# A change to a kernel

A Trainium2 kernel in raw Bass. Each change is traced through the code before it is run; then its result is given, and at the end why.

## The inputs

From the reference program:

~~~python
D_MODEL = 1024
BATCH = 1
SEQ = 1024
DEPTH = 2
GRID_W = 64
N_META = 16
EPS = 1e-6
ATTN_HEADS = 8
ATTN_KV_HEADS = 2
HEAD_DIM = 128
KV_REP = ATTN_HEADS // ATTN_KV_HEADS
ROPE_AXIS_DIM = HEAD_DIM // 2
ROPE_THETA = 10000.0
Q_BLOCK = 128
ATTN_WIDTH = ATTN_HEADS * HEAD_DIM
KV_WIDTH = ATTN_KV_HEADS * HEAD_DIM
S5_WIDTH = D_MODEL
S5_GROUP = 16
S5_GROUPS = S5_WIDTH // S5_GROUP
S5_STATE = 64
EVEN_IN_WIDTH = 2 * ATTN_WIDTH + 2 * KV_WIDTH + 2 * S5_WIDTH
EVEN_SPLITS = (ATTN_WIDTH, ATTN_WIDTH + KV_WIDTH, ATTN_WIDTH + 2 * KV_WIDTH,
               2 * ATTN_WIDTH + 2 * KV_WIDTH, 2 * ATTN_WIDTH + 2 * KV_WIDTH + S5_WIDTH)
MLSTM_WIDTH = 2 * D_MODEL
MLSTM_HEADS = 8
MLSTM_HEAD_V = MLSTM_WIDTH // MLSTM_HEADS
MLSTM_HEAD_QK = MLSTM_HEAD_V // 2
CONV_W = 5
CHUNK = 64
PAD_FRONT = CHUNK - N_META
NEG_BIG = -1e9
N_EVEN = (DEPTH + 1) // 2
N_ODD = DEPTH // 2
kernel_name = 'hybrid_attn_s5_mlstm_encoder'
~~~

The reference program's inputs, by name, type and shape:

~~~text
x: float32 [1, 1024, 1024]
meta_tokens: float32 [16, 1024]
norm_pre: float32 [2, 1024]
norm_post: float32 [2, 1024]
w_in_even: float32 [1, 1024, 4608]
q_norm: float32 [1, 128]
k_norm: float32 [1, 128]
ssm_a_re: float32 [1, 2, 64, 64]
ssm_a_im: float32 [1, 2, 64, 64]
ssm_log_dt: float32 [1, 2, 64]
ssm_b_re: float32 [1, 2, 64, 64, 16]
ssm_b_im: float32 [1, 2, 64, 64, 16]
ssm_c_re: float32 [1, 2, 64, 16, 64]
ssm_c_im: float32 [1, 2, 64, 16, 64]
ssm_d: float32 [1, 1024]
w_glu: float32 [1, 1024, 1024]
b_glu: float32 [1, 1024]
w_out_even: float32 [1, 2048, 1024]
w_in_odd: float32 [1, 1024, 4096]
conv_w: float32 [1, 5, 2048]
conv_b: float32 [1, 2048]
w_q: float32 [1, 8, 256, 128]
w_k: float32 [1, 8, 256, 128]
w_v: float32 [1, 8, 256, 256]
w_igate: float32 [1, 2, 2048, 8]
b_igate: float32 [1, 2, 8]
w_fgate: float32 [1, 2, 2048, 8]
b_fgate: float32 [1, 2, 8]
w_ogate: float32 [1, 2048, 2048]
b_ogate: float32 [1, 2048]
head_norm: float32 [1, 2048]
mlstm_skip: float32 [1, 2048]
w_out_odd: float32 [1, 2048, 1024]
~~~

## The kernel

This version passes the check below. Parts that the changes do not touch are left out, as marked.

~~~python
from contextlib import ExitStack, contextmanager
import math
import numpy as np
import concourse.bass as bass
from concourse import mybir
D = 1024
L = 1040
META = 16
P = 128
KC = D // P
HEADS, KV, HD = 8, 2, 128
G, GP, NS = 64, 16, 64
# ... lines 13 to 16 left out
MH, MV, MK = 8, 256, 128
CONV = 5
GRID_W = 64
EPS = 1e-6
# ... lines 21 to 27 left out
PIECES = [(0, 264), (264, 512), (776, 264)]
# ... lines 29 to 41 left out
class Signal:
    def __init__(self, sem, per=1, credit=0):
        self.sem, self.per, self.credit = sem, per, credit
    def start(self, eng):
        eng.sem_inc(self.sem, self.credit)
    def wait(self, eng, i, k):
        eng.wait_ge(self.sem, i * self.per + (k + self.credit))
class Steps:
    def __init__(self, eng, sem):
        self.eng, self.sem, self.n, self.base = eng, sem, 0, 0
# ... lines 52 to 56 left out
    def free(self, instruction):
        instruction.then_inc(self.sem, 1)
        self.n += 1
        return instruction
    @contextmanager
    def loop(self, count, per):
        before = self.n
# ... lines 64 to 68 left out
def trunk(nc, a, out):
    outer = ExitStack()
    Stage.finished = []
    with outer:
        top = Stage(nc, outer)
# ... lines 74 to 76 left out
        d = dict(
# ... lines 78 to 80 left out
            sz=dram("sz", 2 * KC, P, L), cz=dram("cz", 2 * KC, P, L), qk=dram("qk", MH, 2, P, L),
# ... lines 82 to 99 left out
        sz_stored, cz_stored = ([low.sem(f"{n}_stored{b}") for b in range(2)] for n in ("sz", "cz"))
# ... lines 101 to 127 left out
        with ExitStack() as with_h:
            sh = Stage(nc, with_h)
            h = [sh.sb(n, [P, KC, L], F32R) for n in ("h_hi", "h_lo")]
            units, count = odd_units()
# ... lines 132 to 150 left out
class Stage:
    count = 0
# ... lines 153 to 155 left out
    def sb(self, name, shape, dtype=F32):
        Stage.count += 1
        return self.stack.enter_context(self.nc.sbuf_tensor(f"{name}_{Stage.count}", shape, dtype))
    def ps(self, name, columns):
        Stage.count += 1
        return self.stack.enter_context(self.nc.psum_tensor(f"{name}_{Stage.count}", [P, columns], F32))
    def sem(self, name):
        Stage.count += 1
        self.sems.append(self.nc.alloc_semaphore(f"{name}_{Stage.count}"))
        return self.sems[-1]
# ... lines 166 to 168 left out
def stage(nc):
    with ExitStack() as stack:
        s = Stage(nc, stack)
        yield s
        Stage.finished += s.sems
        if len(Stage.finished) > 100:
            nc.clear_and_free_semaphores(Stage.finished)
            nc.all_engine_barrier()
            Stage.finished = []
def rows_of(region):
    return region[:, PO:PO + L]
# ... lines 180 to 220 stand in the diff
    def __init__(self, nc, s, units, raw, loaded, tiles=None):
        assert units % 2 == 0
        self.nc, self.units = nc, units
        self.tiles = tiles or (KC,) * units
        self.raw, self.loaded = raw, loaded
# ... lines 226 to 229 left out
    def load(self, sp, i, u, source):
        self.split.wait(sp, i, 2 * (u - 1))
        half = self.tiles[u] // 2
        for part in range(2):
            tiles = slice(part * half, (part + 1) * half)
            sp.dma_start(self.raw[:, u % 2, tiles, :], source[:, tiles, :]).then_inc(self.loaded[u % 2][part], 16)
    def split_all(self, gp, turns, ones):
        self.split.start(gp)
        do = Steps(gp, self.steps)
        with do.loop(turns, 2 * self.units) as i:
            for u in range(self.units):
                b, half = u % 2, self.tiles[u] // 2
                for part in range(2):
                    gp.wait_ge(self.loaded[b][part], i * (8 * self.units) + 16 * (u // 2 + 1))
# ... lines 244 to 269 left out
    ROWS.append((sum(n for _, n in ROWS), _m))
# ... lines 271 to 273 left out
def load_rows(sp, a, dst, off, m, sem):
    if off < META:
        sp.dma_start(dst[0:META - off, :], a["meta_tokens"][off:META, :]).then_inc(sem, 16)
        sp.dma_start(dst[META - off:m, :], a["x"][0:off + m - META, :]).then_inc(sem, 16)
        return 32
    sp.dma_start(dst[0:m, :], a["x"][off - META:off - META + m, :]).then_inc(sem, 16)
    return 16
def project_rows(nc, a, d, c, w_out, cat, layer, tiles, given, stored, out=None, h=None, then=None, then_sums=None):
    HK, SL, HQ = KC, 3, 2
    NQ = HK // HQ
    NTL = len(tiles)
# ... lines 285 to 288 left out
    NORMS = 2 if more else 1
    with stage(nc) as s:
# ... lines 291 to 294 left out
        part = early = s.sb("part", [P, 2, D])
# ... lines 296 to 298 left out
        stat = s.sb("stat", [P, NTL, NORMS, 3])
# ... lines 300 to 313 left out
        made = s.sem("rows_made")
        scaled, turned = s.sem("rows_scaled"), s.sem("rows_turned")
# ... lines 316 to 323 left out
        with nc.Block() as block:
            @block.sync
            def _(sp):
# ... lines 327 to 337 left out
                for sem, count in given["ready"][0]:
                    sp.wait_ge(sem, count)
# ... lines 340 to 383 left out
                    sp.dma_start(early[0:m, b, :], d["part"][t, 0:m, :]).then_inc(tile_loaded[b], 16)
# ... lines 385 to 390 left out
                for t, (off, m) in enumerate(tiles):
                    sp.wait_ge(made, t + 1)
                    dst = d["res"][off:off + m, :] if more else out[off - META:off - META + m, :]
# ... lines 394 to 400 left out
            def _(gp):
                for at in range(2 * HK):
                    if at == HK // 2:
                        for sem, count in given["ready"][1]:
                            gp.wait_ge(sem, count)
                    gp.wait_ge(wh_done, at + 1)
                    for n in range(2):
                        cols = slice(n * 512, n * 512 + 512)
                        nc.gpsimd.tensor_tensor(w[1][:, at % HK, cols], wr[:, at % 2, cols],
                                                w[0][:, at % HK, cols].bitcast(F32), ALU.subtract).then_inc(wl_done, 1)
                if then:
                    for u in range(2):
                        for half in range(2):
                            then.split_half(gp, u, half, c["ones"])
# ... lines 415 to 605 left out
    at = 2 * G * GP
# ... lines 607 to 619 left out
def load_given(eng, a, given):
    loaded = given["loaded"]
    for r in range(2):
        rows = slice(r * NS, (r + 1) * NS)
        for q, part in enumerate(("re", "im")):
# ... lines 625 to 632 left out
        for q, part in enumerate(("re", "im")):
# ... lines 634 to 637 left out
def complex_table(eng, do, out, tmp, pw, x, sign, groups=GB):
# ... lines 639 to 649 left out
def s5_states(nc, c, d, t, gates_stored):
    with stage(nc) as s:
# ... lines 652 to 657 left out
        loaded = [s.sem(f"u_loaded{b}") for b in range(2)]
        tab_loaded = [s.sem(f"table_half{half}_loaded") for half in range(2)]
        built = s.flag("table_built")
        turned = s.flag("turned", per=4, credit=8)
# ... lines 662 to 668 left out
            def _(sp):
                for n in range(G // GB):
                    if n < EARLY:
                        if n:
                            for half in range(2):
                                sp.wait_ge(tab_loaded[half], 16 * n)
                        if n >= 2:
                            sp.wait_ge(turned.sem, turned.per * (n - 1) + turned.credit)
                        for half in range(2):
                            g = slice(half * GB // 2, (half + 1) * GB // 2)
                            sp.dma_start(table[:, n % 2, :, g].rearrange("p q g s f -> p q (g s f)"),
                                         d["tab_in"][n][:, :, half, :]).then_inc(tab_loaded[half], 16)
                    if n >= 2:
                        sp.wait_ge(loaded[n % 2], 16 * (n // 2))
                    g = slice(n * GB, (n + 1) * GB)
                    sp.dma_start(us[:, g, :], uv[:, g, :]).then_inc(loaded[n % 2], 16)
            @block.vector
            def _(dve):
                do = Steps(dve, steps)
                do.free(nc.vector.memset(t["Z"][:, 0, :, :], 0.0))
                with do.loop((G // GB - EARLY) // 2, 12) as i:
                    for b in range(2):
                        n = i * 2 + b + EARLY
                        turned.wait(dve, n, -4)
                        g = bass.ds(n * GB, GB)
                        do(complex_table(nc.vector, do, table[:, b], tmp,
                                         t["pw_in"][:, :, :, g].rearrange("p s q g -> p q s g"),
                                         t["B"][:, :, g, :], 1))
                        dve.sem_inc(built.sem, 1)
# ... lines 698 to 727 left out
            def _(act):
                copied.start(act)
                stored.start(act)
                for b in range(2):
                    act.wait_ge(gates_stored[b], 16 * HEADS)
                with act.Fori(0, G // GB // 2) as i:
                    for b in range(2):
                        nb = i * 2 + b
                        for m in range(4):
                            turned.wait(act, nb, m + 1)
                            summed.wait(act, nb, 2 * m + 2 - GB)
                            nc.scalar.activation(wl[:, 2 * m:2 * m + 2, :, :].rearrange("p g q m -> p (g q m)"),
                                                 tp[m % 2][:, :], ACT.Copy).then_inc(copied.sem, 1)
                        for g in range(GB):
                            summed.wait(act, nb, g + 1)
                            gg = bass.ds(nb * GB + g, 1)
                            nc.scalar.activation(
                                t["Z"][:, 1:CH + 1, :, gg].rearrange("p c q g -> p q (c g)"),
                                zp[g % 4][:, 0:2 * CH].rearrange("p (q c) -> p q c", q=2),
                                ACT.Copy).then_inc(stored.sem, 1)
def s5_scan(nc, gp, t, tmp, steps, turns):
    do = Steps(gp, steps)
# ... lines 750 to 765 left out
def s5_outputs(nc, a, c, d, t, vt, given, heads_stored):
    BACK = (T - 1) * GP
    K = 2 * BACK + GP
    HALF = GB // 2
    NB = G // GB
    with stage(nc) as s:
# ... lines 772 to 793 left out
        with nc.Block() as block:
# ... lines 795 to 845 left out
            def _(dve):
# ... lines 847 to 860 left out
                def lags(n):
                    for m in range(2):
# ... lines 863 to 865 left out
                        dst = kt[32 * (n % 2):32 * (n % 2) + GP, m * HALF:(m + 1) * HALF, :]
# ... lines 867 to 937 left out
            def _(gp):
                rows = slice(NS, P)
                gp.wait_ge(set_apart, 2)
                for b in range(2):
                    gp.wait_ge(heads_stored[b], 16 * HEADS)
                for n in range(NB):
                    if n >= 2:
                        gp.wait_ge(done, (n - 1) * GB)
                    for q in range(2):
                        ins = nc.gpsimd.tensor_copy(
                            rhs[rows, n % 2, :, q, ::-1],
                            t["Z"][rows, 0:CH, q, n * GB:(n + 1) * GB].rearrange("p c g -> p g c"))
                    ins.then_inc(gathered[1], 1)
            @block.scalar
            def _(act):
                def evict(n):
                    b = n % 2
                    if n >= 2:
                        act.wait_ge(y_stored[b], 16 * (n // 2))
                    for m in range(GB):
                        at = n * GB + m
                        act.wait_ge(done, at + 1)
                        nc.scalar.activation(ys[:, b, m, :], yp[at % 4][:, 0:CH],
                                             ACT.Gelu_apprx_tanh).then_inc(y_copied, 1)
                    act.wait_ge(y_copied, (n + 1) * GB)
                    act.dma_start(yv[:, n * GB:(n + 1) * GB, :], ys[:, b, :, :]).then_inc(y_stored[b], 16)
                act.wait_ge(lag_copied, 2)
                for j in range(1, T, 2):
                    off = (T - 1 - j) * GP
                    act.dma_start(toe[j * GP:(j + 1) * GP, 0, :, :], kt[0:GP, :, off:off + P]).then_inc(windowed[0], 16)
                for n in range(NB):
                    evict(n)
SCALE = HD ** -0.5
class UnitWeights:
    def __init__(self, nc, s, tiles, buffers=2):
# ... lines 973 to 975 left out
        self.loaded = [[s.sem(f"w_loaded{b}{part}") for part in range(2)] for b in range(2)]
        self.split, self.hi_done = s.sem("w_split"), s.sem("w_hi_done")
        self.piece_done = s.sem("piece_done")
    def load(self, sp, u, source):
        half = self.tiles[u] // 2
        for part in range(2):
# ... lines 982 to 984 left out
            sp.dma_start(self.raw[:, u % 2, tiles, :], source[:, tiles, :]).then_inc(self.loaded[u % 2][part], 16)
    def split_half(self, gp, u, part, ones):
        half = self.tiles[u] // 2
        gp.wait_ge(self.loaded[u % 2][part], 16 * (u // 2 + 1))
        if part == 0 and u >= self.buffers:
            gp.wait_ge(self.piece_done, len(PIECES) * (u - self.buffers + 1))
# ... lines 991 to 996 left out
    def step(self, pe, u, j, k, bank, x, first=True, last=True):
        kc, (off, n) = self.tiles[u], PIECES[j]
# ... lines 999 to 1007 left out
GATE_PARTS = [(0, 4, 0), (4, 8, 1), (8, 9, 0)]
# ... lines 1009 to 1016 left out
def front(nc, a, c, d, h, t, kr, vt, g_stored):
    NB, NTL, NP = 3, len(ROWS), len(PIECES)
    HALF = HD // 4
# ... lines 1020 to 1039 left out
    with stage(nc) as s:
# ... lines 1041 to 1051 left out
        flat_st = st[:, :, :, :].rearrange("p b s c -> p (b s c)")
        tabs = flat_st[:, 0:2 * HG * T * GP], more[:, :]
        ttmp = flat_st[:, 2 * HG * T * GP:4 * HG * T * GP].rearrange("p (q g s f) -> p q g s f", q=2, g=HG, s=T)
        stat = s.sb("stat", [P, NTL, 3])
# ... lines 1056 to 1066 left out
        pt = more[:, 0:8 * G].rearrange("p (q e g) -> p q e g", q=2, e=4)
        a0 = more[:, 8 * G:10 * G].rearrange("p (q g) -> p q g", q=2)
        reg = [s.ps(f"r{b}", 1536) for b in range(2)]
        bank = s.ps("bank0", 512), s.ps("bank1", 512)
        loaded = [s.sem(f"rows_loaded{b}") for b in range(NB)]
        gain_loaded = s.sem("gain_loaded")
        squared, rooted = s.sem("squares_summed"), s.sem("root_done")
        scaled, turned = s.sem("rows_scaled"), s.sem("rows_turned")
# ... lines 1075 to 1079 left out
        read = s.sem("piece_read")
        u_copied, u_stored = s.sem("u_copied"), [s.sem(f"u_stored{b}") for b in range(2)]
        gained, squares, swapped = s.sem("gained"), s.sem("q_squared"), s.sem("swapped")
        ss, root, normed = s.sem("squares_added"), s.sem("q_root_done"), s.sem("normed")
# ... lines 1084 to 1089 stand in the diff
        uv = d["u"].rearrange("s p g c -> g p s c")
        def reads(u, p):
            if u < 2:
                return read, made_at(u, p)
            if u in gate_at:
                return gated, NP * gate_at[u] + p + 1
            return read, NP * copies.index(u) + p + 1
        with nc.Block() as block:
            @block.sync
            def _(sp):
                def load_w(u):
                    kind, n = units[u]
                    col = base[kind] + n * P
                    weights.load(sp, u, win[:, :, col:col + P])
                def load_rows_of(n):
                    if n >= NB:
                        sp.wait_ge(scaled, n - NB + 1)
                    load_rows(sp, a, xt[:, n % NB, :], *ROWS[n], loaded[n % NB])
# ... lines 1108 to 1144 left out
            def _(gp):
                for u in range(len(units)):
                    for part in range(2):
                        if u == weights.buffers and part == 0:
                            gp.wait_ge(weights.piece_done, 2 * NP)
                        weights.split_half(gp, u, part, c["ones"])
            @block.tensor
            def _(pe):
                def turn(n):
                    m = ROWS[n][1]
                    pe.wait_ge(scaled, n + 1)
                    for k in range(KC):
# ... lines 1157 to 1161 left out
                        if k % 4 == 3:
                            ins.then_inc(turned, 1)
# ... lines 1164 to 1170 left out
                def add_squares(r, p):
# ... lines 1172 to 1184 left out
                    nc.tensor.matmul(bank[p % 2][:, 0:m], c["ones"][:, :], sq[:, off:off + m],
                                     start=True, stop=True).then_inc(ss, 1)
                def turn_values(n, part):
                    t0, t1, b = GATE_PARTS[part]
# ... lines 1189 to 1193 left out
                    for i in range(t0, t1):
                        off, m = KEYS[i]
                        last = nc.tensor.transpose(bank[b][0:m, (i - t0) * P:(i - t0 + 1) * P], vf[:, off:off + m],
                                                   c["ident"][:, :])
                    last.then_inc(v_turned, 1)
                def turn_c(n):
# ... lines 1200 to 1202 left out
                    else:
                        pe.wait_ge(c_copied, n)
                    for kk in range(4):
# ... lines 1206 to 1211 stand in the diff
                        step(*one)
                for n, one in enumerate(rest):
                    if n == 6:
                        pe.wait_ge(params, GIVEN_LOADS)
                        pe.wait_ge(lo_done, 2 * NTL)
                        for q in range(2):
                            nc.tensor.transpose(bank[0][:, q * G:(q + 1) * G], a_in[:, q, :], c["ident"][0:G, 0:G])
                        nc.tensor.transpose(bank[0][:, 2 * G:3 * G], d_rows[:, :, :].rearrange("g s p -> g (s p)"),
                                            c["ident"][0:G, 0:G]).then_inc(a_turned, 1)
# ... lines 1221 to 1232 left out
            def _(act):
                def split_h(n):
                    off, m = ROWS[n]
                    for b in range(2):
                        act.wait_ge(turned, 2 * n + b + 1)
# ... lines 1238 to 1240 left out
                def piece(u, p):
# ... lines 1242 to 1246 left out
                    if kind == "u":
                        if p == 0 and u >= 2:
                            act.wait_ge(u_stored[b], 16 * GB * (u // 2))
                        nc.scalar.activation(st[:, b, :, off // T:(off + m) // T].rearrange("p s c -> p c s"),
                                             src.rearrange("p (c s) -> p c s", s=T), ACT.Copy).then_inc(read, 1)
# ... lines 1252 to 1255 left out
                    elif kind in "kq":
# ... lines 1257 to 1262 left out
                        nc.scalar.activation(qg[:, off:off + m], src, ACT.Copy,
                                             scale=c["col"](kind + "_norm", 0)).then_inc(gained, 1)
# ... lines 1265 to 1267 left out
                        act.sem_inc(read, 1)
                    elif kind == "v":
# ... lines 1270 to 1275 left out
                        act.sem_inc(read, 1)
# ... lines 1277 to 1281 left out
                def roots(r, p):
# ... lines 1283 to 1286 left out
                    nc.scalar.activation(rs[:, off:off + m], bank[p % 2][:, 0:m], ACT.Sqrt, bias=c["eps"][:, :],
                                         scale=1.0 / HD).then_inc(root, 1)
                def values_out(n, part):
                    t0, t1, b = GATE_PARTS[part]
                    m = KEYS[t1 - 1][1]
                    act.wait_ge(v_turned, 3 * n + part + 1)
                    nc.scalar.activation(vt[0:m, t0:t1, n, 0:HD],
                                         bank[b][0:m, 0:(t1 - t0) * P].rearrange("p (t f) -> p t f", f=P),
                                         ACT.Copy).then_inc(v_out, 1)
                def finish(u):
# ... lines 1297 to 1302 left out
                        else:
                            act.dma_start(d["q"][n], resn).then_inc(n_stored, 16)
                    if u in gate_at:
                        g = gate_at[u]
# ... lines 1307 to 1312 stand in the diff
                        act.wait_ge(loaded[n % NB], sum(16 * (2 if ROWS[i][0] < META else 1)
                                                        for i in range(n % NB, n + 1, NB)))
                        nc.scalar.activation(sqr[0:m, :], xt[0:m, n % NB, :], ACT.Square,
                                             accum_out=stat[0:m, n, 0:1]).then_inc(squared, 1)
                        act.wait_ge(squared, n + 1)
                        nc.scalar.activation(stat[0:m, n, 1:2], stat[0:m, n, 0:1], ACT.Sqrt, bias=c["eps"][0:m, :],
# ... lines 1319 to 1324 stand in the diff
                    act.wait_ge(asked, 1 if n == 0 else 2)
                    nc.scalar.activation(x[:, dst, :], x[:, src, :], f, scale=scale).then_inc(answered, 1)
                for p in range(1, NP):
                    for u in range(2):
# ... lines 1329 to 1347 left out
            def _(dve):
                v = nc.vector
                do = Steps(dve, steps)
                def lower(n):
                    off, m = ROWS[n]
                    for b in range(2):
                        dve.wait_ge(hi_done, 2 * n + b + 1)
                        v.tensor_tensor(h[1][:, 4 * b:4 * b + 4, off:off + m],
# ... lines 1356 to 1361 stand in the diff
                        m = ROWS[n][1]
                        dve.wait_ge(rooted, n + 1)
                        do(v.reciprocal(stat[0:m, n, 2:3], stat[0:m, n, 1:2]))
                        if n >= 2:
                            dve.wait_ge(turned, 2 * n - 2)
                        v.scalar_tensor_tensor(y[0:m, n % 2, :], xt[0:m, n % NB, :], stat[0:m, n, 2:3], gain[0:m, :],
# ... lines 1368 to 1380 left out
                two(X(1), X(1), ROUND, ALU.add)
# ... lines 1382 to 1386 left out
                dve.sem_inc(asked, 1)
# ... lines 1388 to 1403 left out
                dve.sem_inc(asked, 1)
# ... lines 1405 to 1465 left out
                dve.sem_inc(tables_done, 1)
# ... lines 1467 to 1473 left out
                def normalise(u):
# ... lines 1475 to 1489 left out
                    dve.sem_inc(normed, 1)
                def gate(u):
                    g = gate_at[u]
                    for p, (off, m) in enumerate(PIECES):
                        dve.wait_ge(sig, NP * g + p + 1)
                        dst = resg[g % 2][:, off:off + m]
# ... lines 1496 to 1519 left out
def heads(nc, c, d, kr, vt, t, gates_stored, stored):
    REP = HEADS // KV
    NU, NB = 2 * HEADS, 3
    HEAD = [i + g * REP for i in range(REP) for g in range(KV)]
    WIDE = max(w for _, w, _, _ in PARTS)
# ... lines 1525 to 1531 left out
        at = (n + 2) * NT + (NT * (i + 1) - 1) // PARTS[n % 2][2]
# ... lines 1533 to 1542 left out
    with stage(nc) as s:
        qf = s.sb("q", [P, L])
        q = s.sb("q_hi", [P, L], F32R), s.sb("q_lo", [P, L], F32R)
        sb = s.sb("prob", [P, NB, NT, WIDE])
        top, peak = s.sb("top", [P, WIDE]), s.sb("peak", [P, 5])
# ... lines 1548 to 1550 left out
        reg = ([s.ps(f"long{b}", 1024) for b in range(2)], [s.ps(f"short{b}", 512) for b in range(2)])
# ... lines 1552 to 1596 left out
            def _(gp):
                s5_scan(nc, gp, t, scan_tmp, scan_steps, scan_turns)
# ... lines 1599 to 1798 left out
def s5_glu(nc, a, c, d, given, heads_stored, stored):
    with stage(nc) as s:
# ... lines 1801 to 1804 left out
        both = s.sb("gated_y", [P, 2, L])
        sg, gate, out = s.sb("sigmoid", [P, 2, L]), s.sb("gate", [P, 2, L]), s.sb("out", [P, 2, L])
        reg = [s.ps(f"r{b}", 1536) for b in range(2)]
# ... lines 1808 to 1816 left out
            def _(sp):
                for j in range(KC - 2, KC):
                    sp.wait_ge(given["y_stored"][j % 2], 16 * (KC // 2))
                    load_turned(sp, d, j, late[:, j % 2, :], yl[j])
                for i in range(KC // 2):
                    for b in range(2):
                        if i:
                            weights.load(sp, i, b, glu[:, :, i * 256 + b * P:i * 256 + (b + 1) * P])
                        gated.wait(sp, i, b - 1)
                        sp.dma_start(gate[:, b, :], d["gb"][i * 2 + b]).then_inc(gl[b], 16)
                weights.split.wait(sp, KC // 2, 0)
                w_out = a["w_out_even"].rearrange("(k p) n -> k p n", p=P)
                cat = d["cat"].rearrange("k p t -> p k t")
                for b in range(2):
                    sp.dma_start(given["w"][:, b, :], w_out[b]).then_inc(given["w_loaded"][b], 16)
                for b in range(2):
                    sp.wait_ge(heads_stored[b], 16 * HEADS)
                for q in range(4):
                    k = slice(q * KC // 4, (q + 1) * KC // 4)
                    sp.dma_start(given["x"][q], cat[:, k, 0:FIRST_COLS]).then_inc(given["x_loaded"][q], 16)
            @block.gpsimd
            def _(gp):
                weights.split_all(gp, KC // 2, c["ones"])
            @block.tensor
            def _(pe):
                weights.used.start(pe)
                def rows(k):
                    pe.wait_ge(lod, k + 1)
                    return yr[0][:, k, :], yr[1][:, k, :]
                with pe.Fori(0, KC // 2) as i:
                    for b in range(2):
                        sig.wait(pe, i, b - 1)
                        weights.product(pe, i, b, reg[b], rows)
            @block.scalar
            def _(act):
                sig.start(act)
                for b in range(2):
                    stored[b].start(act)
                for j in range(KC):
                    act.wait_ge(yl[j], 16 * GB)
                    nc.scalar.activation(yr[0][:, j, :], yin[j], ACT.Copy).then_inc(hid, 1)
                with act.Fori(0, KC // 2) as i:
                    for b in range(2):
                        weights.used.wait(act, i, b + 1)
                        gated.wait(act, i, b - 1)
                        nc.scalar.activation(sg[:, b, :], rows_of(reg[b]), ACT.Sigmoid,
                                             bias=c["cols_a"][:, bass.ds(i * 2 + (c["b_glu"] + b), 1)]
                                             ).then_inc(sig.sem, 1)
                    for b in range(2):
                        gated.wait(act, i, b + 1)
                        act.dma_start(d["cat"][i * 2 + (KC + b)], out[:, b, :]).then_inc(stored[b].sem, 16)
            @block.vector
            def _(dve):
                gated.start(dve)
                do = Steps(dve, steps)
                for j in range(KC):
                    dve.wait_ge(hid, j + 1)
                    nc.vector.tensor_tensor(yr[1][:, j, :], yin[j], yr[0][:, j, :].bitcast(F32),
                                            ALU.subtract).then_inc(lod, 1)
                for i in range(KC // 2):
                    for b in range(2):
                        dve.wait_ge(gl[b], i * 16 + 16)
                        stored[b].wait(dve, i, 0)
                        do(nc.vector.tensor_tensor(both[:, b, :].rearrange("p (s c) -> p s c", s=T),
                                                   gate[:, b, :].rearrange("p (c s) -> p s c", s=T),
                                                   yin[2 * i + b].rearrange("p (s c) -> p s c", s=T), ALU.mult))
                        sig.wait(dve, i, b + 1)
                        nc.vector.tensor_tensor(out[:, b, :].rearrange("p (c s) -> p s c", s=T),
                                                both[:, b, :].rearrange("p (s c) -> p s c", s=T),
                                                sg[:, b, :].rearrange("p (s c) -> p s c", s=T),
                                                ALU.mult).then_inc(gated.sem, 1)
def odd_units():
# ... lines 1889 to 1894 left out
    count = len(units)
# ... lines 1896 to 1898 left out
def conv_gates(nc, a, c, d, h, weights, listed, count, raw, sz0, sums, kt_stored, res_stored):
    EDGE = CONV // 2
    N = NT - 1
    F, B = slice(0, MH), slice(32, 40)
    units = listed[0:count]
    at = {unit: u for u, unit in enumerate(units)}
    with stage(nc) as s:
# ... lines 1906 to 1909 left out
        xc = s.sb("xc", [P, 2, 2, L])
# ... lines 1911 to 1933 left out
        NP = len(PIECES)
        with nc.Block() as block:
            @block.sync
            def _(sp):
                for u, (kind, i, b) in enumerate(listed[0:count + 2]):
                    if kind in "qk":
                        weights.load(sp, u, wqv[kind][i])
                    elif u >= 2:
                        col = i * 256 + b * P + (W2 if kind == "z" else 0)
# ... lines 1943 to 1957 left out
            def _(gp):
                for u in range(2, count + 2):
                    for part in range(2):
                        weights.split_half(gp, u, part, c["ones"])
            @block.tensor
            def _(pe):
# ... lines 1964 to 1986 left out
                def turn_keys(i, part):
                    t0, t1, bank = GATE_PARTS[part]
# ... lines 1989 to 2024 left out
            def _(act):
# ... lines 2026 to 2034 left out
                def piece(u, j):
# ... lines 2036 to 2039 left out
                    if kind == "x":
# ... lines 2041 to 2043 left out
                        dst = xm[:, i % 2, b, EDGE + off:EDGE + off + n]
# ... lines 2045 to 2110 left out
            def _(dve):
# ... lines 2112 to 2125 left out
                def tap(i, n, b):
                    col = n * 2 * KC + 2 * i + b
# ... lines 2128 to 2133 left out
                    do(v.tensor_scalar(acc[:, b, :], x[:, 0:L], tap(i, 0, b), c["col"]("conv_b", 2 * i + b),
                                       ALU.mult, ALU.add))
# ... lines 2136 to 2198 left out
def mlstm_z(nc, a, c, d, h, weights, units, first, hs, raw, sz0, kt_stored, sz_stored, cz_stored):
# ... lines 2200 to 2202 left out
    N = NT - 1
    VW = MV + 1
    NP = len(PIECES)
    SLOTS = 2 * NT - 1
    fill, ends_at, evicted_in, tail = cell_slots(units)
    ZS = len(units) - 2
    GROUPS = [range(0, 3), range(3, 6), range(6, 9)]
    with stage(nc) as s:
        sz = [sz0] + [s.sb(f"sz{n}", [P, 2, L]) for n in range(1, 4)]
# ... lines 2212 to 2232 left out
        hp = s.ps("h", 2048)
# ... lines 2234 to 2246 left out
        root_done, scaled, turned = s.sem("root_done"), s.sem("h_scaled"), s.sem("h_turned")
        tanh_done, z_read = s.sem("tanh_done"), s.sem("z_read")
        cz_done, tails_done = s.sem("cz_done"), s.sem("tails_done")
# ... lines 2250 to 2276 left out
        with nc.Block() as block:
            @block.sync
            def _(sp):
                def load_w(u):
                    if u < ZS:
                        _, i, b = units[u]
                        col = W2 + i * 256 + b * P
# ... lines 2284 to 2358 left out
            def _(pe):
# ... lines 2360 to 2409 left out
                def turn(j, n):
                    pe.wait_ge(scaled, 3 * j + n + 1)
                    for t in GROUPS[n]:
                        m = TILES[t][1]
                        for f in range(2):
                            if t < N:
                                dst = hp[:, f * 1024 + t * P:f * 1024 + (t + 1) * P]
                            else:
                                dst = kq[:, f * m:(f + 1) * m]
                            last = nc.tensor.transpose(dst, hs[0:m, t, f * P:(f + 1) * P], c["ident"][0:m, 0:m])
# ... lines 2420 to 2564 left out
            def _(gp):
                def masked(j, t):
# ... lines 2567 to 2571 left out
                    nc.gpsimd.tensor_tensor(D_[0:m, g % 2, :, 0:m], bmb[0:m, :, off:off + m], masks[0:m, :, 0:m],
                                            ALU.add).then_inc(dm_done, 1)
# ... lines 2574 to 2599 left out
            def _(dve):
                v = nc.vector
                do = Steps(dve, steps)
                def take_z(u, p):
                    _, i, b = units[u]
                    off, n = PIECES[p]
                    dst = sz[i % 4][:, b, off:off + n]
                    dve.wait_ge(tanh_done, NP * u + p + 1)
                    v.scalar_tensor_tensor(dst, dst, 1.0, zb[(NP * u + p) % 2][:, 0:n],
                                           ALU.add, ALU.mult).then_inc(z_read, 1)
                def add(j, n, dst, src, t, r):
                    dve.wait_ge(u_made, 2 * N * j + n + 1)
# ... lines 2612 to 2616 left out
                    dve.sem_inc(u_added, 1)
                def denominators(g):
# ... lines 2619 to 2628 left out
                    dve.sem_inc(den_done, 1)
                def both_halves(g):
# ... lines 2631 to 2633 left out
                    v.scalar_tensor_tensor(hs[0:m, t, :], bank(g, 1)[0:m, 0:MV], rd[0:m, 1:2], hf[0:m, :],
                                           ALU.mult, ALU.add).then_inc(hs_done, 1)
                def scale(j, n):
# ... lines 2637 to 2640 left out
                    for t in GROUPS[n]:
# ... lines 2642 to 2644 left out
                def gate_tails(j):
                    m = TILES[N][1]
                    dve.wait_ge(turned, 3 * j + 3)
                    dve.wait_ge(sz_stored[j % 2], 16 * (j // 2 + 1))
                    for f in range(2):
                        dst = sz[j % 4][:, f, N * P:L]
                        v.scalar_tensor_tensor(dst, kq[:, f * m:(f + 1) * m], c["col"]("head_norm", 2 * j + f), dst,
                                               ALU.mult, ALU.mult).then_inc(tails_done, 1)
                def gate(j, f):
                    feature = 2 * j + f
# ... lines 2655 to 2660 stand in the diff
                                    ALU.subtract).then_inc(x_lo, 1)
                early = [(u, p) for u in range(Z_FIRST) for p in range(NP)]
                taken = iter(early)
                do.free(v.memset(ssq[:, :], 0.0))
                do(v.memset(v1[0][:, :, MV:VW], 1.0))
                dve.sem_inc(ones_set, 1)
                for x in (bn, m_n, ln):
                    do.free(v.memset(x, 0.0))
                do.free(v.memset(end[:, :, :], 0.0))
# ... lines 2670 to 2674 left out
                do.free(v.tensor_tensor_scan(e1, keep, lf, 0.0, ALU.mult, ALU.add))
                do(v.tensor_tensor_scan(mn, lf, li, 0.0, ALU.add, ALU.max))
                take_z(*next(taken))
                take_z(*next(taken))
                for dst, src in ((bn, e1), (m_n, mn), (ln, li)):
                    do.free(v.tensor_copy(dst[F, :], src[F, :]))
# ... lines 2681 to 2697 left out
                dve.sem_inc(asked, 1)
                take_z(*next(taken))
                dve.wait_ge(answered, 1)
                dve.sem_inc(rows_ready, 1)
                for u, p in taken:
                    take_z(u, p)
                for q in range(3):
# ... lines 2705 to 2709 left out
                    v.tensor_copy(cols[0:TILES[N][1], N, q, 0:R], view[0:TILES[N][1], N, :]).then_inc(cols_done, 1)
                dve.wait_ge(endl, 32)
                dve.wait_ge(kt_stored, 16 * MH)
                for j in range(MH + 1):
                    for k in range(SLOTS if j < MH else N):
# ... lines 2715 to 2717 left out
                        if j < MH and k < N:
                            add(j, k, cb[:, N - 1 - k, :], None if k == 0 else cb[:, N - k, :], N - k, 1)
                        if t >= 0:
# ... lines 2721 to 2727 left out
                            if t < N:
                                add(j, k, cf[:, (t + 1) % 2, :], None if t == 0 else cf[:, t % 2, :], t, 0)
# ... lines 2730 to 2734 left out
                        if t >= 1:
                            both_halves(NT * j + t - 1)
                        if j and k == 0:
# ... lines 2738 to 2743 stand in the diff
                        if j and k == 7:
                            gate(j - 1, 1)
                        if j == MH - 1 and 1 <= k <= KC:
                            low(k - 1)
def ogate(nc, a, c, d, h, weights, first, sz0, given, sz_stored, cz_stored, stored):
    NP, NO, SLOTS = len(PIECES), 2 * KC, 8
    order = [(2, 0), (3, 0), (2, 1), (3, 1), (0, 1), (1, 1)] + [(o, half) for o in range(4, NO) for half in range(2)]
    seq = [2, 3, 0, 1] + list(range(4, NO))
    at = {unit: first + u for u, unit in enumerate(order)}
    with stage(nc) as s:
        x = [s.sb(n, [P, KC, L], F32R) for n in ("xc_hi", "xc_lo")]
        buf = s.sb("buffer", [P, SLOTS, L])
        og, cz, xc, sz = (buf[:, 2 * n:2 * n + 2, :] for n in range(4))
        reg = [s.ps(f"r{b}", 1536) for b in range(2)]
        xl = [s.sem(f"x_loaded{b}") for b in range(SLOTS)]
        x_hi, x_lo = s.sem("x_hi_done"), s.sem("x_lo_done")
        read, added = s.sem("piece_read"), s.sem("halves_added")
        taken = [s.sem(f"gated_loaded{b}") for b in range(2)]
        made = s.sem("hh_made")
        steps = s.sem("dve_steps")
        wog = a["w_ogate"].rearrange("(h k p) n -> h p k n", p=P, k=KC)
        with nc.Block() as block:
            @block.sync
            def _(sp):
                def operands(n):
                    o = seq[n]
                    sp.wait_ge(x_lo, KC)
                    if n >= 2:
                        sp.wait_ge(made, n - 1)
# ... lines 2773 to 2776 left out
                    for dst, src in ((cz, "cz"), (xc, "xc"), (sz, "sz")):
                        sp.dma_start(dst[:, o % 2, :], d[src][o]).then_inc(taken[o % 2], 16)
# ... lines 2779 to 2785 left out
                sp.wait_ge(made, 4)
# ... lines 2787 to 2793 left out
            def _(gp):
                for u in range(1, len(order)):
                    for part in range(2):
                        weights.split_half(gp, first + u, part, c["ones"])
            @block.tensor
            def _(pe):
                for o, half in order:
                    n = seq.index(o)
                    for p in range(NP):
                        if n >= 2 and (half == 0 or o < 2):
                            pe.wait_ge(read, NP * (n - 2) + p + 1)
                        for k in range(KC):
                            if (o, half) == (2, 1):
                                pe.wait_ge(x_lo, k + 1)
                            weights.step(pe, at[o, half], p, k, reg[o % 2][:, 512 * p:512 * p + 512],
                                         pair(x if half else h), first=(half == 0 or o < 2), last=(half == 1))
            @block.scalar
            def _(act):
                for k in range(KC):
                    act.dma_start(buf[:, k, :], d["xc"][KC + k]).then_inc(xl[k], 16)
# ... lines 2814 to 2819 left out
                for n, o in enumerate(seq):
                    for p, (off, m) in enumerate(PIECES):
# ... lines 2822 to 2829 left out
                        nc.scalar.activation(og[:, o % 2, off:off + m], src,
                                             ACT.Sigmoid, bias=c["col"]("b_ogate", o)).then_inc(read, 1)
                    act.wait_ge(made, n + 1)
                    act.dma_start(d["hh"][o], og[:, o % 2, :]).then_inc(stored[o % 2], 16)
            @block.vector
            def _(dve):
                v = nc.vector
                do = Steps(dve, steps)
                for k in range(KC):
                    dve.wait_ge(x_hi, k + 1)
                    v.tensor_tensor(x[1][:, k, :], buf[:, k, :], x[0][:, k, :].bitcast(F32),
                                    ALU.subtract).then_inc(x_lo, 1)
                for n, o in enumerate(seq):
                    b = o % 2
                    dve.wait_ge(taken[b], 48 * (n // 2 + 1))
                    do(v.scalar_tensor_tensor(xc[:, b, :], xc[:, b, :], c["col"]("mlstm_skip", o), sz[:, b, :],
                                              ALU.mult, ALU.mult))
                    if o < 2:
                        for p, (off, m) in enumerate(PIECES):
# ... lines 2849 to 2857 stand in the diff
    pos[0, META:] = np.repeat(np.arange(n // GRID_W, dtype=np.float32), GRID_W)
    pos[1, META:] = np.tile(np.arange(GRID_W, dtype=np.float32), n // GRID_W)
    axis = HD // 2
    freqs = (np.float32(10000.0) ** (-np.arange(0, axis, 2, dtype=np.float32) / np.float32(axis))).astype(np.float32)
# ... lines 2862 to 2865 left out
    half = HD // 4
# ... lines 2867 to 2873 left out
def scan_starts():
    keep = np.ones((40, L), np.float32)
# ... lines 2876 to 2906 left out
~~~

## The check

Each version is built for the chip and then run in the instruction-level simulator with its race detector on. The run must end, and the outputs must be finite and agree with the reference within bounds. A version can fail by a data race, a semaphore race, a deadlock, NaN or inf, wrong values, a read of memory that it has not written, or a refusal by the build. The simulator fills memory that was never written with NaN and refuses most reads of bytes that still belong to an earlier tile. The race detector takes semaphore waits and drains, with what follows from them, as order. Queue order serves between TensorE's matmuls and transposes, except in the row-tile case below; on another engine it does not order a compute instruction's write after an earlier compute instruction's read, whatever the distance. It also counts as data races, when nothing orders them, two engines on one PSUM bank and 32-partition quadrant, reads included; two matmuls from different row tiles of one tiling mode into one bank and quadrant; and two Pool instructions in which different Q7 cores both read or both write the same 16 partitions, the cores being counted from each operand's start partition. A wait on an engine's compute instruction covers its earlier compute instructions. Most reads of SBUF or PSUM bytes last written under another tensor's name are refused, padding included.

## Change 1, to the kernel above

~~~diff
--- before.py
+++ after.py
@@ -180,41 +180,24 @@
 COLS_A = [("q_norm", 1), ("k_norm", 1), ("b_glu", 8),
           ("conv_b", 16), ("b_ogate", 16), ("head_norm", 16), ("mlstm_skip", 16)]
 def constants(nc, top, a, c):
-    NA = sum(n for _, n in COLS_A)
     c["ident"] = top.sb("ident", [P, P])
     c["ones"] = top.sb("ones", [P, P])
     c["cols_a"] = top.sb("cols_a", [P, 112])
     c["conv_w"] = top.sb("conv_w", [P, CONV * 2 * KC])
     c["eps"] = top.sb("eps", [P, 1])
-    with stage(nc) as s:
-        ra, rb = s.sb("ra", [P, P]), s.sb("rb", [P, P])
-        pt = s.ps("pt", 512)
-        loaded, turned = s.sem("params_loaded"), s.sem("turned")
-        with nc.Block() as block:
-            @block.sync
-            def _(sp):
-                sp.dma_start(c["ident"][:, :], a["ident"]).then_inc(loaded, 16)
-                at = 0
-                for name, n in COLS_A:
-                    c[name] = at
-                    sp.dma_start(ra[at:at + n, :], a[name].rearrange("(r p) -> r p", p=P)).then_inc(loaded, 16)
-                    at += n
-                sp.dma_start(rb[0:CONV * 16, :], a["conv_w"].rearrange("w (r p) -> (w r) p", p=P)).then_inc(loaded, 16)
-            @block.vector
-            def _(dve):
-                nc.vector.memset(c["ones"][:, :], 1.0)
-                nc.vector.memset(c["eps"][:, :], EPS)
-                dve.wait_ge(turned, 1)
-                half = c["head_norm"]
-                nc.vector.tensor_copy(c["cols_a"][:, 0:half], pt[:, 0:half])
-                nc.vector.tensor_scalar(c["cols_a"][:, half:NA], pt[:, half:NA], 0.5, None, ALU.mult)
-                nc.vector.tensor_copy(c["conv_w"][:, :], pt[:, 128:128 + CONV * 16])
-            @block.tensor
-            def _(pe):
-                pe.wait_ge(loaded, 16 * (len(COLS_A) + 2))
-                nc.tensor.transpose(pt[:, 0:NA], ra[0:NA, :], c["ident"][0:NA, 0:NA])
-                nc.tensor.transpose(pt[:, 128:128 + CONV * 16], rb[0:CONV * 16, :],
-                                    c["ident"][0:CONV * 16, 0:CONV * 16]).then_inc(turned, 1)
+    c["ident_loaded"] = top.sem("ident_loaded")
+    at = 0
+    for name, n in COLS_A:
+        c[name] = at
+        at += n
+    with nc.Block() as block:
+        @block.sync
+        def _(sp):
+            sp.dma_start(c["ident"][:, :], a["ident"]).then_inc(c["ident_loaded"], 16)
+        @block.vector
+        def _(dve):
+            nc.vector.memset(c["ones"][:, :], 1.0)
+            nc.vector.memset(c["eps"][:, :], EPS)
     a_cols = c["cols_a"]
     c["col"] = lambda name, i: a_cols[:, c[name] + i:c[name] + i + 1]
 class Weights:
@@ -1084,6 +1067,10 @@
         k_hi, n_stored = s.sem("k_hi"), s.sem("q_stored")
         v_copied, v_turned, v_out = s.sem("v_copied"), s.sem("v_turned"), s.sem("v_out")
         sig, gated = s.sem("sigmoid_done"), s.sem("gated")
+        table_asked = s.sem("root_table_asked")
+        cols_loaded, cols_turned, cols_made = s.sem("cols_loaded"), s.sem("cols_turned"), s.sem("cols_made")
+        NA = sum(n for _, n in COLS_A)
+        ra, rb = flat_st[:, 0:P], flat_st[:, P:2 * P]
         tabled, tab_stored = s.sem("table_built"), [s.sem(f"table_stored{b}") for b in range(2)]
         steps = s.sem("dve_steps")
         win = a["w_in_even"].rearrange("(k p) n -> p k n", p=P)
@@ -1206,6 +1193,12 @@
                         last = nc.tensor.transpose(bank[1][:, kk * P:(kk + 1) * P], c_in[:, q, 4 * k + kk, :],
                                                    c["ident"][:, :])
                     last.then_inc(c_turned, 1)
+                pe.wait_ge(c["ident_loaded"], 16)
+                pe.wait_ge(cols_loaded, 16 * (len(COLS_A) + 1))
+                nc.tensor.transpose(reg[1][:, 0:NA], ra[0:NA, :], c["ident"][0:NA, 0:NA])
+                nc.tensor.transpose(reg[1][:, P:P + CONV * 16], rb[0:CONV * 16, :],
+                                    c["ident"][0:CONV * 16, 0:CONV * 16]).then_inc(cols_turned, 1)
+                pe.wait_ge(cols_made, 1)
                 for n in range(NTL):
                     turn(n)
                     for one in early.get(n, ()):
@@ -1307,6 +1300,11 @@
                         kind, n = units[u]
                         act.wait_ge(gated, NP * (g + 1))
                         act.dma_start(d["g" + kind][n], resg[g % 2]).then_inc(g_stored[g % 2], 16)
+                nc.scalar.activation(stat[:, 0, 1:2], c["eps"][:, :], ACT.Sqrt).then_inc(table_asked, 1)
+                for name, n in COLS_A:
+                    act.dma_start(ra[c[name]:c[name] + n, :], a[name].rearrange("(r p) -> r p", p=P)).then_inc(cols_loaded, 16)
+                act.dma_start(rb[0:CONV * 16, :], a["conv_w"].rearrange("w (r p) -> (w r) p", p=P)).then_inc(cols_loaded, 16)
+                act.wait_ge(table_asked, 1)
                 for n in range(NTL + 1):
                     if n < NTL:
                         m = ROWS[n][1]
@@ -1319,6 +1317,7 @@
                                              scale=1.0 / D).then_inc(rooted, 1)
                     if n:
                         split_h(n - 1)
+                act.wait_ge(cols_made, 1)
                 for u in range(2):
                     piece(u, 0)
                 for n, (f, src, dst, scale) in enumerate(calls):
@@ -1356,6 +1355,12 @@
                                         bank[b][:, 0:4 * m].rearrange("p (k t) -> p k t", k=4),
                                         h[0][:, 4 * b:4 * b + 4, off:off + m].bitcast(F32),
                                         ALU.subtract).then_inc(lo_done, 1)
+                half = c["head_norm"]
+                dve.wait_ge(cols_turned, 1)
+                do.free(v.tensor_copy(c["cols_a"][:, 0:half], reg[1][:, 0:half]))
+                do.free(v.tensor_scalar(c["cols_a"][:, half:NA], reg[1][:, half:NA], 0.5, None, ALU.mult))
+                do(v.tensor_copy(c["conv_w"][:, :], reg[1][:, P:P + CONV * 16]))
+                dve.sem_inc(cols_made, 1)
                 dve.wait_ge(gain_loaded, 16)
                 for n in range(NTL + 1):
                     if n < NTL:
@@ -2655,6 +2660,17 @@
                     col, dst = c["col"]("head_norm", feature), sz[j % 4][:, f, :]
                     v.scalar_tensor_tensor(dst[:, 0:N * P], hp[:, f * 1024:(f + 1) * 1024], col, dst[:, 0:N * P],
                                            ALU.mult, ALU.mult).then_inc(cz_done, 1)
+                def gate_group(j, n):
+                    dve.wait_ge(turned, 3 * j + n + 1)
+                    if n == 2:
+                        gate_tails(j)
+                    t0, t1 = GROUPS[n][0], min(GROUPS[n][-1] + 1, N)
+                    for f in range(2):
+                        dst = sz[j % 4][:, f, t0 * P:t1 * P]
+                        last = v.scalar_tensor_tensor(dst, hp[:, f * 1024 + t0 * P:f * 1024 + t1 * P],
+                                                      c["col"]("head_norm", 2 * j + f), dst, ALU.mult, ALU.mult)
+                        if n == 2:
+                            last.then_inc(cz_done, 1)
                 def low(k):
                     dve.wait_ge(x_hi, k + 1)
                     v.tensor_tensor(h[1][:, k, :], sz[1][:, k % 2, :], h[0][:, k, :].bitcast(F32),
@@ -2738,6 +2754,9 @@
                             both_halves(NT * j - 1)
                         if j and 2 <= k < 5:
                             scale(j - 1, k - 2)
+                        if j == MH and 4 <= k < 7:
+                            gate_group(j - 1, k - 4)
+                            continue
                         if j and k == 6:
                             gate_tails(j - 1)
                             gate(j - 1, 0)
@@ -2849,9 +2868,14 @@
                             dve.wait_ge(weights.piece_done, NP * at[o, 1] + p + 1)
                             part = sz0[:, o, off:off + m]
                             v.tensor_tensor(part, part, reg[b][:, 512 * p:512 * p + m], ALU.add).then_inc(added, 1)
-                    dve.wait_ge(read, NP * (n + 1))
-                    do(v.tensor_tensor(og[:, b, :], og[:, b, :], cz[:, b, :], ALU.mult))
-                    v.tensor_tensor(og[:, b, :], og[:, b, :], xc[:, b, :], ALU.add).then_inc(made, 1)
+                    for off, m, count in ((0, L, NP),) if n < NO - 1 else [(*PIECES[p], p + 1) for p in range(NP)]:
+                        part = slice(off, off + m)
+                        dve.wait_ge(read, NP * n + count)
+                        do(v.tensor_tensor(og[:, b, part], og[:, b, part], cz[:, b, part], ALU.mult))
+                        last = v.tensor_tensor(og[:, b, part], og[:, b, part], xc[:, b, part], ALU.add)
+                        if count < NP:
+                            do(last)
+                    last.then_inc(made, 1)
 def rope_tables():
     n = L - META
     pos = np.zeros((2, L), np.float32)
~~~

### Trace

1. Hunks in diff order.
 - `constants`: its stage (`ra`, `rb`, `pt`, two semaphores) goes. A Block remains that starts the `ident` load on `c["ident_loaded"]` and memsets `ones` and `eps`.
 - `front` declarations: four semaphores, and `ra`, `rb` as columns 0:128 and 128:256 of `flat_st`.
 - `front` PE: waits, two transposes into `reg[1]` columns 0:74 and 128:208, a wait on `cols_made`.
 - `front` ACT: an early Sqrt into `stat[:, 0, 1:2]`, eight DMAs into `ra`/`rb`, a wait on `cols_made` before the pieces.
 - `front` DVE: three copies out of `reg[1]` into `cols_a` and `conv_w`, then `cols_made`.
 - `mlstm_z`: new `gate_group`, called for `j == MH`, `4 <= k < 7`, followed by `continue`.
 - `ogate`: the last output's products are cut into the three pieces.

2. Who orders `ident` now? The load has no wait in its own Block. PE in `front` begins with `pe.wait_ge(c["ident_loaded"], 16)`: one DMA, 16. The printed uses of `ident` are all PE transposes, and this wait precedes those in `front` and the later stages. `eps` and `ones` are still written in a Block that closes before `front`. Closed on the printed lines.

3. Do the column loads count up? `COLS_A` has 7 names, so ACT starts 7 DMAs plus one for `conv_w`: 8 × 16 = 128. PE waits for `16 * (len(COLS_A) + 1)` = 128, the full sum, so no partial count can satisfy it. NA = 1+1+8+16+16+16+16 = 74 rows of `ra`, all written; `rb` has 80 rows written, and 0:80 is read. Outputs are [128, 74] and [128, 80] in fp32 and end at column 208, inside one bank. Legal.

4. Is there a cycle among the new waits? ACT issues its loads before any wait. PE waits for them and increments `cols_turned`; DVE waits for that, copies, and its `do(...)` precedes `cols_made`. PE then goes on to `turn(0)`. ACT meets `split_h(0)`, which needs `turned`, only after issuing the loads. No cycle.

5. Can `ra`/`rb` or `reg[1]` be overwritten too early? ACT writes `st` in `piece` after `act.wait_ge(cols_made, 1)`, which follows `cols_turned` and so both transposes. DVE's table work comes after its own `cols_turned` wait. PE touches `reg[1]` again only after `cols_made`. Another user of `flat_st` could stand in the omitted declarations; none is printed. The early Sqrt writes `stat[:, 0, 1:2]`; ACT waits for `table_asked` before row 0's Sqrt writes there again. Closed.

6. `gate_group`, first trip. GROUPS are 0..2, 3..5 and 6..8. The branch `t < N` with a tail at `TILES[N]`, and group 6..8, give N = 8 and NT = 9. For j = MH = 8 the loop runs `k` over `range(N)`, 0..7. `scale(7, 0)`, `scale(7, 1)`, `scale(7, 2)` are at k = 2, 3, 4. At k = 4, after `scale(7, 2)`, comes `gate_group(7, 0)`: `dve.wait_ge(turned, 22)`, then a read of `hp[:, 0:384]` and, for f = 1, `hp[:, 1024:1408]`.

7. What may PE be doing during that read? `turn(7, 1)` waits only for `scaled` at 3·7+1+1 = 23, and `scale(7, 1)` was at k = 3, before the group read. It transposes t = 3 into `hp[:, 384:512]`, t = 4 into 512:640 and t = 5 into 640:768. A bank is 512 fp32 columns, so columns 0:384 and 384:512 share one bank on all partitions. `turned >= 22` says only that group 0 is complete; nothing printed holds `turn(7, 1)` back until DVE has read. The Trainium skill's PSUM page makes a TensorE write and a VectorE read on one bank and quadrant a collision, even at disjoint columns. Here they are unordered. The second boundary is the same: `gate_group(7, 1)` reads columns 384:768 and `turn(7, 2)` writes t = 6 and 7 at 768:1024, both in the second bank. In the old order, `gate_tails(7)` waited for `turned >= 24` before any gate read, so all three groups were in place.

8. Is the in-place write to `sz[3]` ordered after the store of `sz`? `gate_tails(j)` holds `dve.wait_ge(sz_stored[j % 2], 16 * (j // 2 + 1))`, for j = 7 `sz_stored[1] >= 64`. The old code called `gate_tails(7)` ahead of both gates. Now groups 0 and 1 write `sz[3][:, f, 0:384]` and then `sz[3][:, f, 384:768]` at k = 4 and 5, while `gate_tails(7)` comes only at n = 2, k = 6. The new lines wait only for `turned`, which counts PE work and, on the printed lines, does not show that a DMA has read `sz[3]`. A store of j = 7 may still be reading those bytes. An omitted DVE line could hold such a wait, but none is printed. This is a second unordered pair.

9. What happens at k = 7? `4 <= k < 7` is false, so there is no `continue`. The unchanged `if j and k == 7: gate(j - 1, 1)` follows. It is the call that made feature 15 before the change, so it is reached at j = 8, k = 7. `gate(7, 1)` multiplies `sz[3][:, 1, 0:1024]` by `hp` and `head_norm` a second time. At k = 6 `gate_group(7, 2)` has already incremented `cz_done` for f = 0 and f = 1, 14 + 2 = 16, the count that two per unit gave before; the extra gate makes 17.

10. Consequence of step 9. The second gate reads and rewrites columns that `gate_group` has just written on the same engine, with no wait printed between; the Trainium skill's VectorE page says that the DRAIN does not make a same-engine read-after-write safe. It also writes `sz[3]` after `cz_done` has told the consumer that the feature is ready, so the store of `cz` can overlap it. Were every order to fall well, feature 15 would still be doubly gated in columns 0:1024 or stored half-way.

11. `ogate`. For n = 0..14 the tuple is `(0, L, NP)`, so the old wait `NP * (n + 1)` and one `made` return. For n = 15 the waits are 46, 47, 48; `do(last)` runs for the first two pieces and the third increments `made`. ACT may be writing a later piece of `og`, in other columns. Closed.

12. Weighing. The `front` move and the `ogate` split close. `gate_group` does not: DVE reads a bank of `hp` while PE may be filling its fourth tile, `sz[3]` is overwritten ahead of its store's wait, and a leftover `gate(7, 1)` reworks half the result without order. The bank conflict is met first, at k = 4, together with the `sz` store; the double gating follows at k = 7 and would give wrong values only if no race were reported. The forecast is a data race.

Verdict before the run: it fails with a data race (chance of passing: 3 in 100).

### Result

The version failed with a data race.

~~~text
PsumBankConflict: PSUM bank conflict (core 0): DVE READ(h_336) and the earlier PE WRITE(h_336) both use PSUM bank 2, partitions 0-31, and nothing orders them: the earlier instruction is PE instruction #10206 and engine DVE is only synchronized with PE instructions through #10190.
Prior Instruction I-20424 :  PE Matmult wait:S[h_scaled_369]>=23 out=[dt.float32@h_336_set+384:[[2048, 128], [1, 128]]] in=[dt.float32@ident_1_set:[[128, 128], [1, 128]], dt.float32@room_7_set+768:[[4864, 128], [1, 128]]] start_tensor_calc=True stop_tensor_calc=True is_transpose=True tile_size=(128, 128) tile_position=(0, 0) 
Current Instruction I-23955 : DVE TensorScalarPtr wait:S[h_turned_370]>=22 out=[dt.float32@sz3_310_set:[[2080, 128], [1, 384]]] in=[dt.float32@h_336_set:[[2048, 128], [1, 384]], dt.float32@cols_a_3_set+56:[[112, 128], [1, 1]], dt.float32@sz3_310_set:[[2080, 128], [1, 384]]] op0=AluOpType.mult reverse0=False op1=AluOpType.mult reverse1=False apply_transpose=False is_tensor_scalar_addr=False is_scalar_tensor_tensor=True is_tensor_tensor_scan=False negate_second_output=False 
~~~

## Trying a fix

Step 7 found it: `hp` is `h_336`; `turned` 22 admits the DVE read of 384 columns while PE, released by `scaled` 23, writes at +384 in bank 2. The repair gates whole banks and also mends steps 8 and 9: store wait, leftover gate.

~~~diff
--- before.py
+++ after.py
@@ -2662,13 +2662,14 @@
                                            ALU.mult, ALU.mult).then_inc(cz_done, 1)
                 def gate_group(j, n):
-                    dve.wait_ge(turned, 3 * j + n + 1)
-                    if n == 2:
+                    dve.wait_ge(turned, 3 * j + n + 2)
+                    dve.wait_ge(sz_stored[j % 2], 16 * (j // 2 + 1))
+                    if n == 1:
                         gate_tails(j)
-                    t0, t1 = GROUPS[n][0], min(GROUPS[n][-1] + 1, N)
+                    t0, t1 = n * N // 2, (n + 1) * N // 2
                     for f in range(2):
                         dst = sz[j % 4][:, f, t0 * P:t1 * P]
                         last = v.scalar_tensor_tensor(dst, hp[:, f * 1024 + t0 * P:f * 1024 + t1 * P],
                                                       c["col"]("head_norm", 2 * j + f), dst, ALU.mult, ALU.mult)
-                        if n == 2:
+                        if n == 1:
                             last.then_inc(cz_done, 1)
                 def low(k):
@@ -2755,6 +2756,6 @@
                         if j and 2 <= k < 5:
                             scale(j - 1, k - 2)
-                        if j == MH and 4 <= k < 7:
-                            gate_group(j - 1, k - 4)
+                        if j == MH and 6 <= k < 8:
+                            gate_group(j - 1, k - 6)
                             continue
                         if j and k == 6:
~~~

At `turned` 23, tiles 0 to 3 fill the first bank of each half; `turn(7, 2)` writes only the second banks and `kq`. The second call waits for 24. The `sz` store is awaited first, and `continue` now covers k = 7, so `cz_done` ends at 16. The store wait stands at the old slot k = 6, so a new deadlock is unlikely. Left-out consumers and the later `ogate` split, which the first fault hid, remain the risk. Chance of passing: 85 in 100.

The patched version passed the check.

The pass bears out the two-bank split: at 23 DVE reads the first bank of each half while tiles 6 and 7 of group 2 may go to the second, and tile 8 to `kq`. It cures the conflict and removes the leftover gate; the patched version was not run on a chip. It gives up the three-group cut and the start at k = 4. "also mends steps 8 and 9" takes step 8's race as fact; left-out lines decide it, so the added store wait may be more order than needed.

## Why change 1 failed

The deciding rule is in the Trainium skill's PSUM page and in the check: two engines must not use one bank and quadrant unordered, and disjoint columns do not help. The page measures a TensorE write against a VectorE read as raising an error on the chip, so a run there in which the two overlap is harmed too. Before the change, the wait of `gate_tails(7)` for all three groups stood ahead of every gate read.

The trace in hindsight. The forecast of a data race was right, and step 7 decided it with the very pair that the message names.

Step 8 rested on left-out lines: "This is a second unordered pair" is not shown. The message reports the bank conflict and not the `sz` store, and the patched version waits for that store in any case, so its pass does not settle the point. Step 12 repeats the claim as fact.

Step 9 recounts correctly: 14 + 2 + 1 = 17 for `cz_done`. The patched version lacks that extra gate; the effect described in step 10 was not run. The result leaves the moves in `front` and `ogate` unblamed, and both stay in the patched version, which passed.

To carry over. When a read of PSUM that waited for all groups is split to start after each group, find for every part the 512-column fp32 banks that it reads, and check that each TensorE write into the same bank and quadrant is ordered against the read: either the read waits for it, even where it belongs to a later group, or it waits for the read. Check also that the call being replaced cannot still run on a later trip.
